# Transformer block: dilated attention, gated convolution, convolutional feed-forward, prompt and samples

A Trainium2 kernel in Tile, and a series of changes to it. Each change is traced through the code, then its result is given.

The kernel runs one block over 512 prompt tokens and 32 sample tokens, laid out as two column halves of 272, with weights streamed by DMA and the products of the input, output and feed-forward projections formed from high and low parts on the tensor engine. Python generators emit the work: `interleave` advances a main sequence of `conv_group` and `qkv` steps, a `side` generator of modulation stages and `attn_sample`, the pending `attn_prompt`, and a queue `background` of convolution taps. `qkv` leaves the sample tokens' queries, keys and values in the persistent tiles `qs`, `kn` and `vn`, and `attn_sample(j)` later reads head pairs `2 * j` and `2 * j + 1` from them. Tiles of one tag share its slots, each taking a free one, and semaphores follow from the reads and writes in the order in which the code emits them, so a read is ordered only after writes emitted before it. Attention results collect in `mixO` and convolution results in `mixA`; both are split into `mhi` and `mlo` for the output projection, and a chunked feed-forward follows.

## The inputs

The reference program's inputs, by name, type and shape:

~~~text
x_prompt: float32 [1, 512, 2048]
x_sample: float32 [8, 4, 2048]
cache_win_k: float32 [1, 8, 2048, 16, 64]
cache_win_v: float32 [1, 8, 2048, 16, 64]
state_conv_a: float32 [1, 8, 30, 1024]
state_ffn_conv: float32 [1, 8, 2, 11264]
c_prompt: float32 [1, 2048]
c_sample: float32 [8, 2048]
norm_mix_g: float32 [1, 2048]
norm_ffn_g: float32 [1, 2048]
w_ada: float32 [1, 2048, 12288]
b_ada: float32 [1, 12288]
w_in: float32 [1, 2048, 5120]
conv_a_w: float32 [1, 31, 1024]
conv_a_b: float32 [1, 1024]
ln_a_g: float32 [1, 1024]
ln_a_b: float32 [1, 1024]
q_norm_g: float32 [1, 64]
k_norm_g: float32 [1, 64]
w_out: float32 [1, 2048, 2048]
w_up: float32 [1, 2048, 11264]
ffn_conv_w: float32 [1, 3, 11264]
ffn_conv_b: float32 [1, 11264]
w_down: float32 [1, 5632, 2048]
~~~

## The kernel

This version passes the check below.

~~~python
from collections import deque
from contextlib import ExitStack
from functools import partial
from itertools import chain
import numpy as np
import concourse.bass as bass
import concourse.tile as tile
from concourse import mybir
F32 = mybir.dt.float32
F32R = mybir.dt.float32r
AF = mybir.ActivationFunctionType
ALU = mybir.AluOpType
AX = mybir.AxisListType
PSUM = bass.MemoryType.PSUM
P = 128
D = 2048
KT = D // P
SEQ = 512
DB = 8
DT = 4
HALF = 272
HP = 256
HS = 16
N_HEADS = 16
HD = 64
NP = N_HEADS // 2
DC = 1024
CT = DC // P
W_CONV = 31
D_FF = 5632
FT = D_FF // P
UT = 2 * FT
PAST = 2048
EPS = 1e-6
NEG = -1e30
PATTERNS = ((128, 1), (512, 4), (2048, 16))
NOLD = 896
NKEY = NOLD + DB * DT
USEG = 2 + SEQ
UW = USEG + DB * (2 + DT)
UN = UW - 2
CHUNK = 4
NCHUNK = FT // CHUNK
RAW_W = 3
RAW_S = 4
W_BUFS = 5
T_BUFS = 4
RATE = 2
TAPS = 5
TAPS_END = 6
SIDE2 = 4
PLAN = "a0 a1 h2 a2 h3 a3 h4 a4 h5 a5 h6 a6 a7"
SIDE3 = 1.4
ADA_STAGES = ([(q, 4 + q) for q in range(4)] + [(8, 9), (10, 11)] +
              [(12 + q, 16 + q) for q in range(4)] + [(20, 21), (22, 23)])
D2D = (PAST - DT) * DC // 8
OFF_IDENT, OFF_ONES, OFF_BLK = 0, 128, 256
OFF_HMASK = 384
C_SMALL = 392
C_ROPE = 2 * 2 * HALF
C_PM = 4 * P
C_SM = NKEY
def sample_positions():
    pos = np.arange(PAST)
    keep = (pos >= PAST - 512) | (pos % 16 < DT)
    return pos[keep]
def log_mult(delta):
    m = np.zeros(delta.shape, np.int64)
    for window, dil in PATTERNS:
        m += (delta >= 0) & (delta <= window) & (delta % dil == 0)
    return np.where(m > 0, 8.0 * np.log(np.maximum(m, 1)), NEG).astype(np.float32)
def token_positions():
    s = np.tile(PAST + np.arange(DT), DB // 2)
    return np.concatenate([np.arange(256), s, np.arange(256, 512), s])
def constants():
    small = np.zeros((P, C_SMALL), np.float32)
    small[:, OFF_IDENT:OFF_IDENT + P] = np.eye(P)
    small[:, OFF_ONES:OFF_ONES + P] = 1.0
    small[:, OFF_BLK:OFF_BLK + P] = np.kron(np.eye(2), np.ones((HD, HD)))
    rows = np.arange(P)
    small[:, OFF_HMASK:OFF_HMASK + 8] = ((rows // DT) % 8)[:, None] == np.arange(8)[None, :]
    half = HD // 2
    inv = np.float32(10000.0) ** (-np.arange(half, dtype=np.float32) / np.float32(half))
    ang = inv.astype(np.float32)[:, None] * token_positions().astype(np.float32)[None, :]
    cos, sin = np.cos(ang).astype(np.float32), np.sin(ang).astype(np.float32)
    rope = np.concatenate([np.tile(cos, (4, 1)), np.tile(np.concatenate([-sin, sin]), (2, 1))], axis=1)
    q = np.arange(P)
    pm = np.concatenate([log_mult(128 * (3 - b) + q[:, None] - q[None, :]) for b in range(4)], axis=1)
    t = rows % DT
    old = log_mult(PAST + t[:, None] - sample_positions()[None, :])
    b = rows // 16
    kb, kt = np.arange(DB * DT) // DT, np.arange(DB * DT) % DT
    new = np.where(b[:, None] == kb[None, :], log_mult(t[:, None] - kt[None, :]), np.float32(NEG))
    sm = np.concatenate([old, new], axis=1)
    return small, rope.astype(np.float32), pm.astype(np.float32), sm.astype(np.float32)
def build(ctx, tc, A):
    nc = tc.nc
    def pool(name, bufs=1, space=None, side=None, to=ctx):
        kw = {"name": name, "bufs": bufs}
        if space is not None:
            kw["space"] = space
        if side is not None:
            kw["side"] = side
        return to.enter_context(tc.tile_pool(**kw))
    pers = pool("pers")
    wp = pool("wp")
    hlp = pool("hlp")
    halfp = pool("halfp", bufs=2)
    ps_main = pool("ps_main", bufs=2, space=PSUM)
    def f32(p, shape, name, **kw):
        return p.tile(shape, F32, name=name, **kw)
    def main_ps():
        return ps_main.tile([P, 2, 512], F32, name="acc")
    def halves(t):
        return t[:, :, 0:HALF]
    def pv(t):
        return t[:, :, 0:HP]
    def sv(t):
        return t[:, :, HP:HALF]
    def sv4(t):
        return t[:, :, HP:HALF].rearrange("p c (b t) -> p c b t", t=DT)
    def strided(view, dims):
        return bass.AP(view.tensor, view.offset, [list(view.ap[0])] + dims)
    def per_batch(ap):
        return ap.rearrange("p (c b o) -> p c b o", c=2, o=1).broadcast_to([P, 2, DB // 2, DT])
    small = f32(pers, [P, C_SMALL], "small")
    nc.scalar.dma_start(small, A["c_small"])
    ident = small[:, OFF_IDENT:OFF_IDENT + P]
    ones = small[:, OFF_ONES:OFF_ONES + P]
    blk = small[:, OFF_BLK:OFF_BLK + P]
    hmask = small[:, OFF_HMASK:OFF_HMASK + 8]
    cin = f32(pers, [P, KT, 9], "cin")
    nc.scalar.dma_start(cin, A["cT"])
    params = f32(pers, [P, 96 + 2 * KT + 2], "params")
    nc.scalar.dma_start(params, A["params"])
    b_ada = params[:, 0:96]
    g_mix = params[:, 96:96 + KT]
    g_ffn = params[:, 96 + KT:96 + 2 * KT]
    cw = f32(pers, [P, CT, W_CONV + 3], "cw")
    nc.scalar.dma_start(cw, A["conv_a"])
    qkg = f32(pers, [P, 4], "qkg")
    nc.scalar.dma_start(qkg, A["qk_g"])
    eps_t = f32(pers, [P, 1], "eps_t")
    nc.vector.memset(eps_t, EPS)
    modT = f32(pers, [P, 96, 9], "modT")
    SH1, SC1, G1, SH2, SC2, G2 = (16 * i for i in range(6))
    silc = cin
    silu_ins = nc.scalar.activation(silc, cin, AF.Silu).ins
    def raw_tile():
        return wp.tile([P, 1024], F32, name="raw_s", bufs=RAW_S)
    def load_w(src):
        raw = wp.tile([P, 1024], F32, name="raw_w", bufs=RAW_W)
        ins = nc.sync.dma_start(raw, src).ins
        return raw.rearrange("p (u a m) -> p u a m", u=2, m=P), ins
    def split_w(r3):
        hi = wp.tile([P, 4, P], F32R, name="whi", bufs=3)
        lo = wp.tile([P, 4, P], F32R, name="wlo", bufs=3)
        pace[0] = split(hi, lo, r3)
        return hi, lo
    def mm3(out, whi, wlo, xhi, xlo, start, stop):
        prods = ((whi, xhi), (whi, xlo), (wlo, xhi))
        for i, (w, x) in enumerate(prods):
            for c in range(2):
                nc.tensor.matmul(out[:, c, 0:HALF], lhsT=w, rhs=x[:, c, :],
                                 start=start and i == 0, stop=stop and i == 2)
    def mm_unit(out, src, xhi, xlo, k0, start, stop):
        raw, ins = load_w(src)
        for u in range(2):
            hi, lo = split_w(raw[:, u])
            for a in range(4):
                k = 4 * u + a
                mm3(out, hi[:, a, :], lo[:, a, :], xhi[:, k0 + k], xlo[:, k0 + k],
                    start and k == 0, stop and k == 7)
        return ins
    def mm_pair_unit(outs, src, xhi, xlo, k0, start, stop):
        raw, _ = load_w(src)
        for u in range(2):
            hi, lo = split_w(raw[:, u])
            for a in range(4):
                k = 2 * u + a // 2
                mm3(outs[a % 2], hi[:, a, :], lo[:, a, :], xhi[:, k0 + k], xlo[:, k0 + k],
                    start and k == 0, stop and k == 3)
    def run(*gens):
        for g in gens:
            for _ in g:
                pass
    background = deque()
    pend = [iter(())]
    heads = set()
    pace = [None]
    def tick(n):
        for _ in range(min(n, len(background))):
            with tc.issue_after(pace[0]):
                background.popleft()()
    def interleave(main, side, rate, bg):
        due = 0.0
        for n, _ in enumerate(main):
            tick(bg)
            if n % 2:
                next(pend[0], None)
            due += rate
            while due >= 1.0:
                due -= 1.0
                next(side, None)
    def ada_stage(psp, tmp, s):
        ps = psp.tile([P, 512], F32, name="x", bufs=1)
        for kt in range(KT):
            t = raw_tile()
            nc.sync.dma_start(t, A["w_ada"][s, kt])
            for j in range(4):
                nc.tensor.matmul(ps[32 * j:32 * j + 9, 0:256], lhsT=silc[:, kt, :],
                                 rhs=t[:, 256 * j:256 * j + 256], start=kt == 0, stop=kt == KT - 1)
            yield
        st = tmp.tile([P, 256], F32, name="ast", bufs=1)
        nc.gpsimd.memset(st, 0.0)
        for j in range(4):
            nc.scalar.copy(st[32 * j:32 * j + 9, 0:256], ps[32 * j:32 * j + 9, 0:256])
        pt = psp.tile([P, 512], F32, name="m")
        for q in range(2):
            nc.tensor.transpose(pt[:, q * P:(q + 1) * P], st[:, q * P:(q + 1) * P], ident)
        pt_v = pt[:, 0:256].rearrange("p (s j x) -> p j s x", s=2, x=32)
        for u in range(2):
            t0 = 4 * ADA_STAGES[s][u]
            nc.vector.tensor_tensor(
                modT[:, t0:t0 + 4, :].rearrange("p (j s) r -> p j s r", j=2),
                pt_v[:, 2 * u:2 * u + 2, :, 0:9],
                b_ada[:, t0:t0 + 4].rearrange("p (j s o) -> p j s o", j=2, o=1).broadcast_to([P, 2, 2, 9]),
                op=ALU.add)
    def scale_fold(base, gains, k0, n):
        m = modT[:, base + k0:base + k0 + n, :]
        nc.vector.scalar_tensor_tensor(
            m, m, 1.0, gains[:, k0:k0 + n].rearrange("p (k o) -> p k o", o=1).broadcast_to([P, n, 9]),
            op0=ALU.add, op1=ALU.mult)
    def wtile(tmp):
        return tmp.tile([P, 2, HALF], F32, name="w", bufs=W_BUFS)
    def newton(dst, r, v, tmp, add, mul):
        a = wtile(tmp)
        nc.vector.scalar_tensor_tensor(a, v, add, r, op0=ALU.add, op1=ALU.mult)
        nc.vector.scalar_tensor_tensor(a, a, mul, r, op0=ALU.mult, op1=ALU.mult)
        nc.vector.scalar_tensor_tensor(dst, a, 1.5, r, op0=ALU.add, op1=ALU.mult)
    def rstd_from(ps, n, tmp, dst):
        r = wtile(tmp)
        nc.scalar.activation(r, halves(ps), AF.Ln, bias=eps_t[:, 0:1], scale=1.0 / n)
        nc.scalar.activation(r, r, AF.Exp, scale=-0.5)
        newton(dst, r, halves(ps), tmp, n * EPS, -0.5 / n)
    def sumsq(acc, src, tmp, first):
        if first:
            nc.scalar.activation(acc, src, AF.Square)
        else:
            sq = wtile(tmp)
            nc.scalar.activation(sq, src, AF.Square)
            nc.vector.tensor_tensor(acc, acc, sq, op=ALU.add)
    def ones_sum(ps, w, src, start=True, stop=True):
        for c in range(2):
            nc.tensor.matmul(ps[:, c, 0:HALF], lhsT=w, rhs=src[:, c, :], start=start, stop=stop)
    def modulated(xk, rstd, sc, sh, hi, lo, tmp):
        xn = wtile(tmp)
        nc.vector.tensor_tensor(xn, xk, rstd, op=ALU.mult)
        nc.scalar.activation(pv(xn), pv(xn), AF.Identity, bias=modT[:, sh, 0:1], scale=modT[:, sc, 0:1])
        nc.vector.tensor_tensor(sv4(xn), sv4(xn), per_batch(modT[:, sc, 1:9]), op=ALU.mult)
        nc.vector.tensor_tensor(sv4(xn), sv4(xn), per_batch(modT[:, sh, 1:9]), op=ALU.add)
        nc.scalar.copy(hi, xn)
        nc.vector.tensor_tensor(lo, xn, hi.bitcast(F32), op=ALU.subtract)
    def gated_add(dst, ps, gate, tmp):
        nc.vector.scalar_tensor_tensor(pv(dst), pv(ps), modT[:, gate, 0:1], pv(dst),
                                       op0=ALU.mult, op1=ALU.add)
        t = tmp.tile([P, 2, HS], F32, name="tg")
        nc.vector.tensor_tensor(t.rearrange("p c (b t) -> p c b t", t=DT), sv4(ps),
                                per_batch(modT[:, gate, 1:9]), op=ALU.mult)
        nc.vector.tensor_tensor(sv(dst), sv(dst), t, op=ALU.add)
    def split(hi, lo, src):
        nc.scalar.copy(hi, src)
        return nc.vector.tensor_tensor(lo, src, hi.bitcast(F32), op=ALU.subtract).ins
    def hl_tiles():
        return (hlp.tile([P, KT, 2, HALF], F32R, name="hhi"), hlp.tile([P, KT, 2, HALF], F32R, name="hlo"))
    def half_tile():
        return halfp.tile([P, 8, 2, HALF], F32, name="half")
    mid = ctx.enter_context(ExitStack())
    psm = pool("psm", bufs=3, space=PSUM, to=mid)
    with tc.issue_after(silu_ins):
        nc.scalar.preload_act_table_set("natural_log_exp_and_others")
    b1 = mid.enter_context(ExitStack())
    wk = pool("wk", bufs=4, to=b1)
    w_in = A["w_in"]
    rope = f32(wk, [P, 2, 2, HALF], "rope", bufs=1)
    pm = f32(wk, [P, C_PM], "pm", bufs=1)
    mixO = mixA = None
    qs = f32(pers, [P, NP, 2, HS], "qs")
    kn = f32(pers, [P, NP, 2, HS], "kn")
    vn = f32(pers, [P, NP, 2, HS], "vn")
    r1 = mid.enter_context(ExitStack())
    part = f32(pool("partp", to=r1, side="right"), [P, 6, 2, HALF], "part")
    def qkr_tile():
        return wk.tile([P, 2, HALF], F32, name="qkr", bufs=4)
    xh = [half_tile(), half_tile()]
    for i in range(4):
        nc.sync.dma_start(xh[i // 2][:, 4 * (i % 2):4 * (i % 2) + 4], A["xT"][:, 4 * i:4 * i + 4])
    ssum = qkr_tile()
    for k in range(KT):
        sumsq(ssum, xh[k // 8][:, k % 8], wk, k == 0)
    rstd1 = qkr_tile()
    ps = main_ps()
    ones_sum(ps, ones, ssum)
    rstd_from(ps, D, wk, rstd1)
    hhi, hlo = hl_tiles()
    nc.scalar.dma_start(rope, A["c_rope"])
    nc.scalar.dma_start(pm, A["c_pm"])
    for s in range(4):
        run(ada_stage(psm, wk, s))
        scale_fold(SC1, g_mix, 4 * s, 4)
        for k in range(4 * s, 4 * s + 4):
            modulated(xh[k // 8][:, k % 8], rstd1, SC1 + k, SH1 + k, hhi[:, k], hlo[:, k], wk)
        for i in range(3):
            pss = [main_ps(), main_ps()]
            mm_pair_unit(pss, A["w_in0"][i, s], hhi, hlo, 4 * s, True, True)
            for j in range(2):
                dst = part[:, 2 * i + j]
                if s == 0:
                    nc.scalar.copy(dst, halves(pss[j]))
                else:
                    nc.vector.tensor_tensor(dst, halves(pss[j]), dst, op=ALU.add)
    mixO = half_tile()
    def qk_tile(src, n, dst_new, hp):
        sq = wtile(wk)
        nc.scalar.activation(sq, src, AF.Square)
        qg = wtile(wk)
        for s in range(4):
            a, b = 32 * s, 32 * (s ^ 1)
            nc.scalar.copy(qg[a:a + 32], src[b:b + 32])
        r = wtile(wk)
        ss = []
        for c in range(2):
            s_ps = psm.tile([P, 512], F32, name="m")
            nc.tensor.matmul(s_ps[:, 0:HALF], lhsT=blk, rhs=sq[:, c, :], start=True, stop=True)
            nc.scalar.activation(r[:, c], s_ps[:, 0:HALF], AF.Ln, bias=eps_t[:, 0:1], scale=1.0 / HD)
            ss.append(s_ps)
        nc.scalar.activation(r, r, AF.Exp, scale=-0.5)
        for c in range(2):
            nc.vector.scalar_tensor_tensor(sq[:, c], ss[c][:, 0:HALF], HD * EPS, r[:, c], op0=ALU.add, op1=ALU.mult)
        out = qkr_tile()
        nc.vector.scalar_tensor_tensor(out, src, qkg[:, n:n + 1], rope[:, 0], op0=ALU.mult, op1=ALU.mult)
        nc.vector.scalar_tensor_tensor(qg, qg, qkg[:, 2 + n:3 + n], rope[:, 1], op0=ALU.mult, op1=ALU.mult)
        nc.vector.scalar_tensor_tensor(sq, sq, -0.5 / HD, r, op0=ALU.mult, op1=ALU.mult)
        nc.vector.scalar_tensor_tensor(r, sq, 1.5, r, op0=ALU.add, op1=ALU.mult)
        nc.vector.tensor_tensor(out, out, qg, op=ALU.add)
        nc.vector.tensor_tensor(out, out, r, op=ALU.mult)
        nc.gpsimd.tensor_copy(dst_new[:, hp], sv(out))
        return out
    def attn_prompt(hp, qr, kr, vt):
        for qi in range(4):
            n = P * (qi + 1)
            pts = []
            for par in range(2):
                rows = slice(HD * par, HD * par + HD)
                s_ps = psm.tile([P, 512], F32, name="m")
                lq = qr[rows, qi // 2, P * (qi % 2):P * (qi % 2) + P]
                if qi == 3:
                    nc.tensor.matmul(s_ps, lhsT=lq, rhs=kr[rows, :, 0:HP], start=True, stop=True)
                else:
                    n0 = min(n, HP)
                    nc.tensor.matmul(s_ps[:, 0:n0], lhsT=lq, rhs=kr[rows, 0, 0:n0], start=True, stop=True)
                    if qi == 2:
                        nc.tensor.matmul(s_ps[:, HP:n], lhsT=lq, rhs=kr[rows, 1, 0:P], start=True, stop=True)
                p = wk.tile([P, 512], F32, name="t2k", bufs=T_BUFS)
                st = wk.tile([P, 3], F32, name="st", bufs=8)
                nc.vector.tensor_tensor_reduce(p[:, 0:n], s_ps[:, 0:n], pm[:, 512 - n:512], scale=1.0,
                                               scalar=-3.0e38, op0=ALU.add, op1=ALU.max, accum_out=st[:, 0:1])
                nc.scalar.mul(st[:, 1:2], st[:, 0:1], -0.125)
                nc.scalar.activation(p[:, 0:n], p[:, 0:n], AF.Exp, bias=st[:, 1:2], scale=0.125, accum_out=st[:, 2:3])
                nc.vector.reciprocal(st[:, 0:1], st[:, 2:3])
                nc.scalar.mul(p[:, 0:n], p[:, 0:n], st[:, 0:1])
                t_ps = psm.tile([P, 512], F32, name="m")
                for kj in range(qi + 1):
                    nc.tensor.transpose(t_ps[:, P * kj:P * kj + P], p[:, P * kj:P * kj + P], ident)
                pt = wk.tile([P, 512], F32, name="t2k", bufs=T_BUFS)
                nc.scalar.copy(pt[:, 0:n], t_ps[:, 0:n])
                pts.append(pt)
            o_ps = psm.tile([P, 512], F32, name="m")
            for kj in range(qi + 1):
                for par in range(2):
                    rows = slice(HD * par, HD * par + HD)
                    nc.tensor.matmul(o_ps[rows, 0:P], lhsT=vt[:, kj, rows],
                                     rhs=pts[par][:, P * kj:P * kj + P], start=kj == 0, stop=kj == qi,
                                     skip_group_check=True)
            nc.scalar.copy(mixO[:, hp, qi // 2, P * (qi % 2):P * (qi % 2) + P], o_ps[:, 0:P])
            yield
    def project(t):
        if t < 6:
            return part[:, t]
        ps = main_ps()
        mm_unit(ps, w_in[t, 0], hhi, hlo, 0, True, False)
        yield
        mm_unit(ps, w_in[t, 1], hhi, hlo, 8, False, True)
        src = wtile(wk)
        nc.scalar.copy(src, halves(ps))
        yield
        return src
    def qkv(hp):
        src = yield from project(3 * hp)
        qr = qk_tile(src, 0, qs, hp)
        src = yield from project(3 * hp + 1)
        kr = qk_tile(src, 1, kn, hp)
        nc.scalar.dma_start(A["o_k_p"][hp], pv(kr))
        vT = yield from project(3 * hp + 2)
        nc.scalar.dma_start(A["o_v_p"][hp], pv(vT))
        nc.gpsimd.tensor_copy(vn[:, hp], sv(vT))
        run(pend[0])
        vt = wk.tile([P, 4, P], F32, name="vt", bufs=1)
        t_ps = psm.tile([P, 512], F32, name="m")
        for kj in range(4):
            nc.tensor.transpose(t_ps[:, P * kj:P * kj + P],
                                vT[:, kj // 2, P * (kj % 2):P * (kj % 2) + P], ident)
        nc.scalar.copy(vt.rearrange("p a b -> p (a b)"), t_ps)
        pend[0] = attn_prompt(hp, qr, kr, vt)
        heads.add(hp)
        yield
    def finish_attention():
        yield from pend[0]
    def ada_rest(stages, psp, tmp):
        for s in stages:
            yield from ada_stage(psp, tmp, s)
    def gate_tile(ps_g):
        sig = wtile(wk)
        sig_ins = nc.scalar.activation(sig, halves(ps_g), AF.Sigmoid).ins
        with tc.issue_after(sig_ins):
            nc.scalar.preload_act_table_set("natural_log_exp_and_others")
        return sig
    def conv_tile(i, ps_v, sig):
        g_p = r2p.tile([P, 30 + SEQ], F32, name="g_p", bufs=2)
        g_s = r2p.tile([P, DB, 30 + DT], F32, name="g_s", bufs=2)
        nc.gpsimd.memset(g_p[:, 0:30], 0.0)
        nc.scalar.dma_start(g_s, A["state_a"][i])
        nc.vector.tensor_tensor(g_p[:, 30:].rearrange("p (c n) -> p c n", c=2), pv(ps_v), pv(sig), op=ALU.mult)
        nc.vector.tensor_tensor(g_s.rearrange("p (c b) w -> p c b w", c=2)[:, :, :, 30:],
                                sv4(ps_v), sv4(sig), op=ALU.mult)
        acc = mixA[:, i]
        pa = pv(acc)
        def win(j):
            return g_p[:, j:j + SEQ].rearrange("p (c n) -> p c n", c=2)
        def tap(j):
            nc.vector.scalar_tensor_tensor(pa, win(j), cw[:, i, j:j + 1], pa, op0=ALU.mult, op1=ALU.add)
        def sample(c):
            pr = wk.tile([P, 4, DT, W_CONV + 1], F32, name="t2k", bufs=T_BUFS)
            win_s = strided(g_s[:, 4 * c:4 * c + 4, :], [[30 + DT, 4], [1, DT], [1, W_CONV]])
            taps = cw[:, i, 0:W_CONV].rearrange("p (a o j) -> p a o j", a=1, o=1).broadcast_to([P, 4, DT, W_CONV])
            nc.vector.tensor_tensor(pr[:, :, :, 0:W_CONV], win_s, taps, op=ALU.mult)
            nc.vector.tensor_reduce(sv4(acc)[:, c], pr[:, :, :, 0:W_CONV], axis=AX.X, op=ALU.add)
            if c:
                nc.vector.tensor_scalar(sv(acc), sv(acc), cw[:, i, W_CONV:W_CONV + 1], None, op0=ALU.add)
                nc.scalar.dma_start(A["o_ca_s"][i], g_s)
        nc.scalar.activation(pa, win(0), AF.Identity, bias=cw[:, i, W_CONV:W_CONV + 1], scale=cw[:, i, 0:1])
        nc.scalar.dma_start(A["o_ca_p"][i], g_p[:, SEQ:])
        background.extend(partial(sample, c) for c in range(2))
        background.extend(partial(tap, j) for j in range(1, W_CONV))
    def conv_group(i):
        sig = None
        for t in (1, 0):
            ps = main_ps()
            for h in range(2):
                mm_unit(ps, w_in[24 + 2 * i + t, h], hhi, hlo, 8 * h, h == 0, h == 1)
                if h and t:
                    sig = gate_tile(ps)
                elif h:
                    conv_tile(i, ps, sig)
                yield
    hk = NOLD // 2
    def attn_sample(j):
        while not {2 * j, 2 * j + 1} <= heads and j < 3:
            yield
        qb = r2p.tile([P, DB, 2, 32], F32, name="qb")
        nc.gpsimd.memset(qb, 0.0)
        for n in range(2):
            for par in range(2):
                rows = slice(HD * par, HD * par + HD)
                for o in range(2):
                    col = 16 * o + (2 * n + par) * DT
                    nc.gpsimd.tensor_copy(qb.rearrange("p (b o) n x -> p b o n x", o=2)[rows, :, o, n, col:col + DT],
                                          qs[rows, 2 * j + n].rearrange("p c (b o t) -> p (c b) o t", o=2, t=DT)[:, :, o])
        p = r2p.tile([P, NKEY], F32, name="p")
        st = wk.tile([P, 6], F32, name="sst", bufs=2)
        for h in range(2):
            w = hk + 32 * h
            s_ps = psm.tile([P, 512], F32, name="x", bufs=1)
            for o in range(2):
                for n in range(2):
                    ks = []
                    for u in range(2):
                        t = raw_tile()
                        nc.sync.dma_start(t[:, 0:2 * hk], A["kT_c"][j, h, o, n, u])
                        ks += [t[:, 0:hk], t[:, hk:2 * hk]]
                    for g in range(4):
                        nc.tensor.matmul(s_ps[32 * g:32 * g + 32, 0:hk], lhsT=qb[:, 2 * g + o, n, :],
                                         rhs=ks[g], start=o == 0 and n == 0, stop=o == 1 and n == 1,
                                         skip_group_check=True)
                    if h:
                        for g in range(4):
                            nc.tensor.matmul(s_ps[32 * g:32 * g + 32, hk:w], lhsT=qb[:, 2 * g + o, n, :],
                                             rhs=kn[:, 2 * j + n].rearrange("p c n -> p (c n)"),
                                             start=False, stop=o == 1 and n == 1, skip_group_check=True)
                yield
            nc.vector.tensor_tensor_reduce(p[:, h * hk:h * hk + w], s_ps[:, 0:w], smk[:, h * hk:h * hk + w], scale=1.0,
                                           scalar=st[:, 0:1] if h else -3.0e38, op0=ALU.add, op1=ALU.max,
                                           accum_out=st[:, 2 * h:2 * h + 1])
        nc.vector.tensor_scalar(st[:, 3:4], st[:, 2:3], -0.125, None, op0=ALU.mult)
        nc.scalar.activation(p, p, AF.Exp, bias=st[:, 3:4], scale=0.125, accum_out=st[:, 4:5])
        nc.vector.reciprocal(st[:, 5:6], st[:, 4:5])
        nc.vector.tensor_scalar(p, p, st[:, 5:6], None, op0=ALU.mult)
        yield
        o_ps = psm.tile([P, 512], F32, name="x", bufs=1)
        for kt in range(8):
            w = P if kt < 7 else 32
            if kt == 4:
                vnew = r2p.tile([DB * DT, 2, 256], F32, name="vnew")
                t_ps = psm.tile([P, 512], F32, name="m")
                for n in range(2):
                    nc.tensor.transpose(t_ps[0:32, P * n:P * n + P], vn[:, 2 * j + n].rearrange("p c n -> p (c n)"), ident)
                for n in range(2):
                    nc.scalar.copy(vnew[:, n], t_ps[0:32, 0:256])
            if kt % 4 == 0:
                t_ps = psm.tile([P, 512], F32, name="m")
                for q in range(4):
                    wq = P if kt + q < 7 else 32
                    nc.tensor.transpose(t_ps[0:wq, P * q:P * q + P], p[:, P * (kt + q):P * (kt + q) + wq], ident)
                pT = wk.tile([P, 512], F32, name="t2k", bufs=T_BUFS)
                if kt == 0:
                    nc.scalar.copy(pT, t_ps)
                else:
                    nc.scalar.copy(pT[:, 0:384], t_ps[:, 0:384])
                    nc.scalar.copy(pT[0:32, 384:512], t_ps[0:32, 384:512])
            rhs = []
            for u in range(2):
                if kt < 7:
                    t = raw_tile()
                    nc.sync.dma_start(t, A["v_c"][j, kt, u])
                    rhs += [t[:, 0:512], t[:, 512:1024]]
                else:
                    rhs += [vnew.rearrange("p a b -> p (a b)")] * 2
            for g in range(4):
                c0 = P * (kt % 4) + 32 * g
                nc.tensor.matmul(o_ps[32 * g:32 * g + 32, :], lhsT=pT[0:w, c0:c0 + 32], rhs=rhs[g],
                                 start=kt == 0, stop=kt == 7)
            yield
        om = wk.tile([P, 8, HD], F32, name="t2k", bufs=T_BUFS)
        nc.vector.tensor_tensor(om, o_ps.rearrange("p (h d) -> p h d", d=HD),
                                hmask.rearrange("p (h o) -> p h o", o=1).broadcast_to([P, 8, HD]), op=ALU.mult)
        od = wk.tile([P, HD], F32, name="t2k", bufs=T_BUFS)
        nc.vector.tensor_reduce(od, om.rearrange("p h d -> p d h"), axis=AX.X, op=ALU.add)
        t_ps = psm.tile([P, 512], F32, name="m")
        nc.tensor.transpose(t_ps[0:HD, 0:P], od, ident)
        src = t_ps[0:HD, 0:P].rearrange("p (c b n r t) -> p c b n r t", c=2, n=2, r=2, t=DT)
        for n in range(2):
            for par in range(2):
                nc.scalar.copy(sv4(mixO[HD * par:HD * par + HD, 2 * j + n]), src[:, :, :, n, par, :])
        yield
    run(qkv(0), qkv(1))
    r1.close()
    mixA = half_tile()
    r2 = mid.enter_context(ExitStack())
    r2p = pool("r2", to=r2, side="right")
    smk = f32(r2p, [P, C_SM], "smk")
    nc.scalar.dma_start(smk, A["c_sm"])
    side = chain(ada_rest(range(4, 6), psm, wk), attn_sample(0), ada_rest(range(6, 8), psm, wk), attn_sample(1),
                 ada_rest(range(8, 10), psm, wk), attn_sample(2))
    interleave(chain.from_iterable(conv_group(int(k[1])) if k[0] == "a" else qkv(int(k[1])) for k in PLAN.split()),
               side, RATE, TAPS)
    run(side)
    side = attn_sample(3)
    for n, _ in enumerate(qkv(7)):
        tick(TAPS_END)
        next(pend[0], None)
        if n > 3:
            for _ in range(4):
                next(side)
    tick(len(background))
    ps = main_ps()
    for i in range(CT):
        ones_sum(ps, ones, mixA[:, i], start=i == 0, stop=i == CT - 1)
    mean = wtile(wk)
    nc.scalar.activation(mean, halves(ps), AF.Copy, scale=-1.0 / DC)
    ps = main_ps()
    for i in range(CT):
        nc.vector.tensor_tensor(mixA[:, i], mixA[:, i], mean, op=ALU.add)
        sq = wtile(wk)
        nc.scalar.activation(sq, mixA[:, i], AF.Square)
        ones_sum(ps, ones, sq, start=i == 0, stop=i == CT - 1)
    rstd = wtile(wk)
    rstd_from(ps, DC, wk, rstd)
    mhi, mlo = hl_tiles()
    for i in range(CT):
        nc.vector.tensor_tensor(mixA[:, i], mixA[:, i], rstd, op=ALU.mult)
        silu_ins = nc.scalar.activation(mixA[:, i], mixA[:, i], AF.Silu, bias=cw[:, i, W_CONV + 2:W_CONV + 3],
                                        scale=cw[:, i, W_CONV + 1:W_CONV + 2]).ins
        split(mhi[:, i], mlo[:, i], mixA[:, i])
    with tc.issue_after(silu_ins):
        nc.scalar.preload_act_table_set("natural_log_exp_and_others")
    x2 = [half_tile()]
    nc.scalar.dma_start(x2[0], A["xT"][:, 0:8])
    def gated(m, ps, tmp):
        gated_add(x2[m // 8][:, m % 8], ps, G1 + m, tmp)
    def first_pair(h, tmp):
        pss = [main_ps(), main_ps()]
        for q in range(2):
            mm_pair_unit(pss, A["w_out0"][2 * h + q], mhi, mlo, 8 * h + 4 * q, q == 0, q == 1)
            yield
        for j in range(2):
            gated(j, pss[j], tmp)
    def conv_half():
        yield from first_pair(0, wk)
        for m in range(2, 8):
            ps = main_ps()
            mm_unit(ps, A["w_out"][m, 0], mhi, mlo, 0, True, True)
            gated(m, ps, wk)
            yield
    side = chain(finish_attention(), side)
    interleave(conv_half(), side, SIDE2, 0)
    run(side)
    scale_fold(SC2, g_ffn, 0, KT)
    nc.scalar.dma_start(A["o_k_n"], kn)
    nc.scalar.dma_start(A["o_v_n"], vn)
    for i in range(CT):
        split(mhi[:, 8 + i], mlo[:, 8 + i], mixO[:, i])
    r2.close()
    b1.close()
    o1 = mid.enter_context(ExitStack())
    op = pool("op", bufs=4, to=o1)
    x2.append(half_tile())
    nc.scalar.dma_start(x2[1], A["xT"][:, 8:16])
    ssum2 = op.tile([P, 2, HALF], F32, name="ssum", bufs=1)
    def rest():
        yield from first_pair(1, op)
        for m in range(2):
            sumsq(ssum2, x2[0][:, m], op, m == 0)
        for m in range(2, KT):
            ps = main_ps()
            for h in range(1 if m < 8 else 0, 2):
                mm_unit(ps, A["w_out"][m, h], mhi, mlo, 8 * h, h == 0 or m < 8, h == 1)
                yield
            gated(m, ps, op)
            sumsq(ssum2, x2[m // 8][:, m % 8], op, False)
    side = ada_rest(range(10, 12), psm, op)
    interleave(rest(), side, SIDE3, 0)
    run(side)
    rstd2 = op.tile([P, 2, HALF], F32, name="rstd", bufs=1)
    ps = main_ps()
    ones_sum(ps, ones, ssum2)
    rstd_from(ps, D, op, rstd2)
    h2hi, h2lo = hl_tiles()
    for k in range(KT):
        modulated(x2[k // 8][:, k % 8], rstd2, SC2 + k, SH2 + k, h2hi[:, k], h2lo[:, k], op)
    mid.close()
    fs = ctx.enter_context(ExitStack())
    psf = pool("psf", bufs=2, space=PSUM, to=fs)
    fp = pool("fp", bufs=1, to=fs)
    fw = f32(fp, [P, UT, 4], "fw")
    nc.scalar.dma_start(fw, A["ffn_conv"])
    copies = [(n, b, i) for n in "kv" for b in range(DB) for i in range(8)]
    turn = [0]
    def ffn_ps():
        turn[0] += 1
        if turn[0] % 2:
            return main_ps()
        return psf.tile([P, 2, 512], F32, name="acc2")
    def shift_cache(ins, n=1):
        for _ in range(n):
            if copies:
                name, b, i = copies.pop(0)
                with tc.issue_after(ins):
                    nc.sync.dma_start(
                        A[f"o_{name}_s"][b, i * D2D:(i + 1) * D2D].rearrange("(p f) -> p f", p=P),
                        A[f"cache_{name}"][b, DT * DC + i * D2D:DT * DC + (i + 1) * D2D].rearrange("(p f) -> p f", p=P))
    def up_conv(m, st_in, tails, slot, ps=None):
        if ps is None:
            ps = ffn_ps()
            for h in range(2):
                ins = mm_unit(ps, A["w_up"][m, h], h2hi, h2lo, 8 * h, h == 0, h == 1)
                if h:
                    shift_cache(ins)
        us = fp.tile([P, UW], F32, name="us", bufs=2)
        seg = us[:, USEG:].rearrange("p (b w) -> p b w", w=2 + DT)
        nc.gpsimd.memset(us[:, 0:2], 0.0)
        nc.gpsimd.tensor_copy(seg[:, :, 0:2], st_in[:, slot])
        nc.scalar.copy(us[:, 2:USEG].rearrange("p (c n) -> p c n", c=2), pv(ps))
        nc.scalar.copy(us[:, USEG:].rearrange("p (c b w) -> p c b w", c=2, w=2 + DT)[:, :, :, 2:], sv4(ps))
        nc.gpsimd.tensor_copy(tails[:, slot, 0, :], us[:, SEQ:SEQ + 2])
        nc.gpsimd.tensor_copy(tails[:, slot, 1:9, :], seg[:, :, DT:DT + 2])
        acc = fp.tile([P, UN], F32, name="ca", bufs=2)
        nc.scalar.activation(acc, us[:, 0:UN], AF.Identity, bias=fw[:, m, 3:4], scale=fw[:, m, 0:1])
        for j in (1, 2):
            nc.vector.scalar_tensor_tensor(acc, us[:, j:j + UN], fw[:, m, j:j + 1], acc, op0=ALU.mult, op1=ALU.add)
        return acc
    acts = {}
    def up_pair(f, st_in, tails, j):
        pss = (None, None)
        if f == 0:
            pss = (ffn_ps(), ffn_ps())
            for q in range(4):
                mm_pair_unit(pss, A["w_up0"][q], h2hi, h2lo, 4 * q, q == 0, q == 3)
        gt = up_conv(f, st_in, tails, 2 * j, pss[0])
        vl = up_conv(FT + f, st_in, tails, 2 * j + 1, pss[1])
        nc.scalar.activation(gt, gt, AF.Silu)
        a = fp.tile([P, 2, HALF], F32, name="a", bufs=1)
        nc.vector.tensor_tensor(pv(a), gt[:, 0:SEQ].rearrange("p (c n) -> p c n", c=2),
                                vl[:, 0:SEQ].rearrange("p (c n) -> p c n", c=2), op=ALU.mult)
        def smp(t):
            return strided(t[:, USEG:UN], [[24, 2], [6, 4], [1, DT]])
        nc.vector.tensor_tensor(sv4(a), smp(gt), smp(vl), op=ALU.mult)
        hi = fp.tile([P, 2, HALF], F32R, name="ahi", bufs=6)
        lo = fp.tile([P, 2, HALF], F32R, name="alo", bufs=6)
        split(hi, lo, a)
        acts[f] = (hi, lo)
    def down(c, last):
        for mp in range(8):
            raw, ins = load_w(A["w_down"][c, mp])
            if mp % 2:
                shift_cache(ins)
            for j in range(2):
                m = 2 * mp + j
                hi, lo = split_w(raw[:, j])
                ps = ffn_ps()
                for k in range(CHUNK):
                    ahi, alo = acts[CHUNK * c + k]
                    mm3(ps, hi[:, k, :], lo[:, k, :], ahi, alo, k == 0, k == CHUNK - 1)
                xm = x2[m // 8][:, m % 8]
                gated_add(xm, ps, G2 + m, fp)
                if last:
                    nc.scalar.dma_start(A["o_y"][m], xm)
    for c in range(NCHUNK):
        st_in = fp.tile([P, 2 * CHUNK, DB, 2], F32, name="st_in", bufs=2)
        nc.scalar.dma_start(st_in, A["state_f"][c])
        tails = fp.tile([P, 2 * CHUNK, 9, 2], F32, name="tails", bufs=2)
        for j in range(CHUNK):
            up_pair(CHUNK * c + j, st_in, tails, j)
            if c and j == 1:
                down(c - 1, False)
        nc.scalar.dma_start(A["o_fc"][c], tails)
    down(NCHUNK - 1, True)
    assert not copies
def tok(xp, xs):
    s = xs.reshape(DB * DT, -1)
    return np.concatenate([xp[0:256], s[0:16], xp[256:512], s[16:32]], axis=0)
def untok(y):
    p = np.concatenate([y[0:256], y[272:528]], axis=0)
    s = np.concatenate([y[256:272], y[528:544]], axis=0)
    return p, s
def chan(a, n):
    return np.asarray(a).reshape(n, P).T
def kernel(**inputs):
    import concourse.bacc as _bacc
    from concourse.bass_utils import run_bass_kernel_spmd as _run
    I = {k: np.asarray(v) for k, v in inputs.items()}
    small, rope, pm, sm = constants()
    def units(w, tiles):
        a = w.reshape(2, 8, P, -1, P)
        a = a.transpose(3, 0, 2, 1, 4)
        return np.ascontiguousarray(a[tiles].reshape(len(tiles), 2, P, 8 * P))
    xT = np.ascontiguousarray(tok(I["x_prompt"][0], I["x_sample"]).T.reshape(KT, P, 2, HALF).transpose(1, 0, 2, 3))
    c9 = np.concatenate([I["c_prompt"], I["c_sample"]], axis=0)
    cT = np.ascontiguousarray(c9.T.reshape(KT, P, 9).transpose(1, 0, 2))
    params = np.concatenate([chan(I["b_ada"][0], 96), chan(I["norm_mix_g"][0], KT), chan(I["norm_ffn_g"][0], KT),
                             np.zeros((P, 2), np.float32)], axis=1)
    conv_a = np.concatenate([I["conv_a_w"][0], I["conv_a_b"], I["ln_a_g"], I["ln_a_b"]], axis=0)
    conv_a = np.ascontiguousarray(conv_a.T.reshape(CT, P, W_CONV + 3).transpose(1, 0, 2))
    ffn_conv = np.concatenate([I["ffn_conv_w"][0], I["ffn_conv_b"]], axis=0)
    ffn_conv = np.ascontiguousarray(ffn_conv.T.reshape(UT, P, 4).transpose(1, 0, 2))
    qk_g = np.stack([np.tile(np.roll(g, s), 2) for s in (0, HD // 2) for g in (I["q_norm_g"][0], I["k_norm_g"][0])],
                    axis=1)
    def pair_units(w, pairs):
        a = w.reshape(4, 4, P, -1, P)[:, :, :, pairs]
        return np.ascontiguousarray(a.transpose(3, 0, 2, 1, 4, 5).reshape(len(pairs), 4, P, 8 * P))
    a_tiles = [t for i in range(CT) for t in (i, CT + i)]
    qkv_tiles = [16 + 8 * n + hp for hp in range(NP) for n in range(3)]
    w_in = units(I["w_in"][0], np.array(qkv_tiles + a_tiles))
    w_in0 = pair_units(I["w_in"][0], np.array(qkv_tiles[:6]).reshape(3, 2))
    w_out0 = pair_units(I["w_out"][0], np.array([[0, 1]]))[0]
    w_up0 = pair_units(I["w_up"][0], np.array([[0, FT]]))[0]
    w_ada = I["w_ada"][0].reshape(KT, P, 24, 512)[:, :, np.array(ADA_STAGES)]
    w_ada = np.ascontiguousarray(w_ada.transpose(2, 0, 1, 3, 4).reshape(len(ADA_STAGES), KT, P, 1024))
    w_out = units(I["w_out"][0], np.arange(16))
    w_up = units(I["w_up"][0], np.arange(UT))
    w_down = I["w_down"][0].reshape(NCHUNK, CHUNK, P, 8, 2, P).transpose(0, 3, 2, 4, 1, 5)
    w_down = np.ascontiguousarray(w_down.reshape(NCHUNK, 8, P, 8 * P))
    sa = I["state_conv_a"][0].transpose(2, 0, 1).reshape(CT, P, DB, 30)
    state_a = np.zeros((CT, P, DB, 30 + DT), np.float32)
    state_a[..., 0:30] = sa
    sf = I["state_ffn_conv"][0].transpose(2, 0, 1).reshape(2, NCHUNK, CHUNK, P, DB, 2)
    state_f = np.ascontiguousarray(sf.transpose(1, 3, 2, 0, 4, 5).reshape(NCHUNK, P, 2 * CHUNK, DB, 2))
    pos = sample_positions()
    kc, vc = I["cache_win_k"][0], I["cache_win_v"][0]
    kT_c = kc[:, pos].transpose(0, 2, 3, 1).reshape(DB, 4, 2, P, 2, NOLD // 2)
    kT_c = kT_c.reshape(2, 2, 2, 4, 2, P, 2, NOLD // 2)
    kT_c = np.ascontiguousarray(kT_c.transpose(3, 6, 2, 4, 0, 5, 1, 7).reshape(4, 2, 2, 2, 2, P, NOLD))
    v_c = vc[:, pos].reshape(2, 4, 7, P, 4, 256)
    v_c = np.ascontiguousarray(v_c.transpose(4, 2, 0, 3, 1, 5).reshape(4, 7, 2, P, 4 * 256))
    arrays = {
        "c_small": small, "c_rope": rope.reshape(P, 2, 2, HALF), "c_pm": pm, "c_sm": sm,
        "xT": xT, "cT": cT, "params": params, "conv_a": conv_a, "ffn_conv": ffn_conv, "qk_g": qk_g,
        "w_ada": w_ada, "w_in": w_in, "w_in0": w_in0, "w_out0": w_out0, "w_up0": w_up0, "w_out": w_out, "w_up": w_up, "w_down": w_down,
        "state_a": state_a, "state_f": state_f, "kT_c": kT_c, "v_c": v_c,
        "cache_k": kc.reshape(DB, PAST * DC), "cache_v": vc.reshape(DB, PAST * DC),
    }
    arrays = {k: np.ascontiguousarray(v) for k, v in arrays.items()}
    outs = {
        "o_y": (KT, P, 2, HALF), "o_k_p": (NP, P, 2, HP), "o_v_p": (NP, P, 2, HP),
        "o_k_n": (P, NP, 2, HS), "o_v_n": (P, NP, 2, HS),
        "o_ca_p": (CT, P, 30), "o_ca_s": (CT, P, DB, 30 + DT),
        "o_fc": (NCHUNK, P, 2 * CHUNK, 9, 2),
        "o_k_s": (DB, (PAST - DT) * DC), "o_v_s": (DB, (PAST - DT) * DC),
    }
    nc = _bacc.Bacc("TRN2", target_bir_lowering=False, num_devices=1)
    aps = {k: nc.dram_tensor(k, a.shape, mybir.dt.from_np(a.dtype), kind="ExternalInput").ap()
           for k, a in arrays.items()}
    for k, s in outs.items():
        aps[k] = nc.dram_tensor(k, s, F32, kind="ExternalOutput").ap()
    with tile.TileContext(nc, schedule_with_timeline_sim=True) as tc, ExitStack() as ctx:
        build(ctx, tc, aps)
    r = _run(nc, [arrays], core_ids=[0]).results[0]
    R = {k: np.asarray(r[k]) for k in outs}
    yp, ys = untok(R["o_y"].reshape(D, 2 * HALF).T)
    def heads(a):
        return np.ascontiguousarray(a.reshape(DC, SEQ).T.reshape(1, 1, SEQ, N_HEADS, HD))
    def new_rows(a):
        return a.reshape(2, HD, NP, DB, DT).transpose(3, 4, 2, 0, 1).reshape(DB, DT, N_HEADS, HD)
    def window(old, new):
        return np.concatenate([old.reshape(DB, PAST - DT, N_HEADS, HD), new_rows(new)], axis=1)[None]
    fc = R["o_fc"].reshape(NCHUNK, P, CHUNK, 2, 9, 2).transpose(4, 5, 3, 0, 2, 1).reshape(9, 2, 2 * D_FF)
    return (
        np.ascontiguousarray(yp)[None], np.ascontiguousarray(ys).reshape(DB, DT, D),
        heads(R["o_k_p"]), heads(R["o_v_p"]),
        np.ascontiguousarray(R["o_ca_p"].reshape(DC, 30).T)[None, None],
        np.ascontiguousarray(fc[0])[None, None],
        window(R["o_k_s"], R["o_k_n"]), window(R["o_v_s"], R["o_v_n"]),
        np.ascontiguousarray(R["o_ca_s"].reshape(DC, DB, 30 + DT)[:, :, DT:].transpose(1, 2, 0))[None],
        np.ascontiguousarray(fc[1:9])[None],
    )
~~~

## The check

Each version is built for the chip and then run in the instruction-level simulator with its race detector on. The run must end, and the outputs must be finite and agree with the reference within bounds. A version can fail by a data race (a PSUM bank conflict among them), a semaphore race, a deadlock, NaN or inf, wrong values, a read of memory that it has not written, or a refusal by the build. The simulator fills memory that was never written with NaN and refuses most reads of bytes that still belong to an earlier tile. Tile gives a tile its slot at its first write; tiles of one tag take their slots in the order in which the code first writes them, while other ready work may be reordered; a deadlock over slots is found when the kernel is built.

## Change 1, to the kernel above

~~~diff
--- before.py
+++ after.py
@@ -45,11 +45,11 @@
 RAW_S = 4
 W_BUFS = 5
 T_BUFS = 4
-RATE = 2
-TAPS = 5
+RATE = 1.85
+TAPS = 4
 TAPS_END = 6
 SIDE2 = 4
-PLAN = "a0 a1 h2 a2 h3 a3 h4 a4 h5 a5 h6 a6 a7"
+PLAN = "a0 h2 a1 h3 a2 h4 a3 h5 a4 h6 a5 a6 a7"
 SIDE3 = 1.4
 ADA_STAGES = ([(q, 4 + q) for q in range(4)] + [(8, 9), (10, 11)] +
               [(12 + q, 16 + q) for q in range(4)] + [(20, 21), (22, 23)])
@@ -155,7 +155,7 @@
     def split_w(r3):
         hi = wp.tile([P, 4, P], F32R, name="whi", bufs=3)
         lo = wp.tile([P, 4, P], F32R, name="wlo", bufs=3)
-        pace[0] = split(hi, lo, r3)
+        split(hi, lo, r3)
         return hi, lo
     def mm3(out, whi, wlo, xhi, xlo, start, stop):
         prods = ((whi, xhi), (whi, xlo), (wlo, xhi))
@@ -187,11 +187,9 @@
     background = deque()
     pend = [iter(())]
     heads = set()
-    pace = [None]
     def tick(n):
         for _ in range(min(n, len(background))):
-            with tc.issue_after(pace[0]):
-                background.popleft()()
+            background.popleft()()
     def interleave(main, side, rate, bg):
         due = 0.0
         for n, _ in enumerate(main):
@@ -270,7 +268,7 @@
         nc.vector.tensor_tensor(sv(dst), sv(dst), t, op=ALU.add)
     def split(hi, lo, src):
         nc.scalar.copy(hi, src)
-        return nc.vector.tensor_tensor(lo, src, hi.bitcast(F32), op=ALU.subtract).ins
+        nc.vector.tensor_tensor(lo, src, hi.bitcast(F32), op=ALU.subtract)
     def hl_tiles():
         return (hlp.tile([P, KT, 2, HALF], F32R, name="hhi"), hlp.tile([P, KT, 2, HALF], F32R, name="hlo"))
     def half_tile():
@@ -365,10 +363,10 @@
                 st = wk.tile([P, 3], F32, name="st", bufs=8)
                 nc.vector.tensor_tensor_reduce(p[:, 0:n], s_ps[:, 0:n], pm[:, 512 - n:512], scale=1.0,
                                                scalar=-3.0e38, op0=ALU.add, op1=ALU.max, accum_out=st[:, 0:1])
-                nc.scalar.mul(st[:, 1:2], st[:, 0:1], -0.125)
+                nc.vector.tensor_scalar(st[:, 1:2], st[:, 0:1], -0.125, None, op0=ALU.mult)
                 nc.scalar.activation(p[:, 0:n], p[:, 0:n], AF.Exp, bias=st[:, 1:2], scale=0.125, accum_out=st[:, 2:3])
                 nc.vector.reciprocal(st[:, 0:1], st[:, 2:3])
-                nc.scalar.mul(p[:, 0:n], p[:, 0:n], st[:, 0:1])
+                nc.vector.tensor_scalar(p[:, 0:n], p[:, 0:n], st[:, 0:1], None, op0=ALU.mult)
                 t_ps = psm.tile([P, 512], F32, name="m")
                 for kj in range(qi + 1):
                     nc.tensor.transpose(t_ps[:, P * kj:P * kj + P], p[:, P * kj:P * kj + P], ident)
~~~

The change reorders `PLAN`, lowers `RATE` and `TAPS`, drops the `pace` ordering around background work, and moves two softmax scalings in `attn_prompt` from the scalar to the vector engine. Two things are to be checked: whether all background work on a `g_p` tile is emitted before `conv_tile` two groups later writes that slot, and whether `attn_sample` reads `qs`, `kn` and `vn` only after `qkv` writes them.

`conv_tile` appends 2 `sample` and 30 `tap` closures, 32 in all, to the FIFO `background`; `interleave` pops `TAPS = 4` after each main step. `conv_group` has 4 steps and calls `conv_tile` in the last, before that step's `tick(bg)`; `qkv` has 7 steps. For `a0` to `a4` an `h` entry follows, so 4 + 28 = 32 closures leave before the next group. After `a5` the pops are 4, then 16 in `a6`, then 12 in the first three steps of `a7`: 32. Group 5's work is all emitted when group 7 takes its `g_p` slot, one of two.

`attn_sample(0)` follows `run(qkv(0), qkv(1))`. For `j` of 1 and 2 the generator yields until `heads` holds both indices, and `heads.add(hp)` stands after the three writes. `attn_sample(3)` starts at `n` = 4 of `qkv(7)`, past the `qs` and `kn` copies of pair 7. Its `kt == 4` read of `vn` falls in its tenth `next(side)`, at `n` = 6, after the `vn` copy. The moved scalings keep their operands in `st` and `p`, ordered by tracked dependencies.

Verdict: it passes the check.

Result: the version passed the check.

## Change 2, on top of change 1

~~~diff
--- before.py
+++ after.py
@@ -45,7 +45,7 @@
 RAW_S = 4
 W_BUFS = 5
 T_BUFS = 4
-RATE = 1.85
+RATE = 2
 TAPS = 4
 TAPS_END = 6
 SIDE2 = 4
@@ -465,6 +465,12 @@
     def attn_sample(j):
         while not {2 * j, 2 * j + 1} <= heads and j < 3:
             yield
+        vnew = r2p.tile([DB * DT, 2, 256], F32, name="vnew")
+        t_ps = psm.tile([P, 512], F32, name="m")
+        for n in range(2):
+            nc.tensor.transpose(t_ps[0:32, P * n:P * n + P], vn[:, 2 * j + n].rearrange("p c n -> p (c n)"), ident)
+        for n in range(2):
+            nc.scalar.copy(vnew[:, n], t_ps[0:32, 0:256])
         qb = r2p.tile([P, DB, 2, 32], F32, name="qb")
         nc.gpsimd.memset(qb, 0.0)
         for n in range(2):
@@ -507,13 +513,6 @@
         o_ps = psm.tile([P, 512], F32, name="x", bufs=1)
         for kt in range(8):
             w = P if kt < 7 else 32
-            if kt == 4:
-                vnew = r2p.tile([DB * DT, 2, 256], F32, name="vnew")
-                t_ps = psm.tile([P, 512], F32, name="m")
-                for n in range(2):
-                    nc.tensor.transpose(t_ps[0:32, P * n:P * n + P], vn[:, 2 * j + n].rearrange("p c n -> p (c n)"), ident)
-                for n in range(2):
-                    nc.scalar.copy(vnew[:, n], t_ps[0:32, 0:256])
             if kt % 4 == 0:
                 t_ps = psm.tile([P, 512], F32, name="m")
                 for q in range(4):
~~~

The change sets `RATE` to 2 and moves the building of `vnew` from the `kt == 4` step of `attn_sample` to just after its wait on `heads`. Two things are to be checked: whether the single `vnew` slot is free of its last reader when the next `attn_sample` writes it, and whether `vn` holds head pairs `2 * j` and `2 * j + 1` when `attn_sample` transposes them, for every `j`.

`r2p` gives a tag one buffer by default, so each `vnew` reuses the same slot. Its last readers are the `kt` = 7 matmuls into `o_ps`. `chain` exhausts one `attn_sample` before the next begins, and `run(side)` ends the third before `side = attn_sample(3)`. Every reader is emitted ahead of the next write, so the slot is released in time.

`while not {2 * j, 2 * j + 1} <= heads and j < 3:` guards `j` = 0, 1 and 2, but for `j` = 3 it is false at once. Each `project` in `qkv(7)` yields twice: `n` = 0 and 1 for the query, 2 and 3 for the key, 4 and 5 for the value. The first `next(side)` comes at `n` = 4, when the value projection has done one `mm_unit` of two.

At that point the transposes read `vn[:, 6]` and `vn[:, 7]`. `nc.gpsimd.tensor_copy(vn[:, hp], sv(vT))` for pair 7 is emitted only after `n` = 5, so the read of `vn[:, 7]` has no write to wait for. Columns 128 to 255 of `t_ps[0:32, 0:256]` come from memory never written, and half of what the copies into `vnew` read is NaN.

Verdict: it produces NaN or inf.

Result: the version produced NaN or inf.

~~~text
NonfiniteError: m_8502 has 4096 nan elements, 50%
~~~

## Change 3, to the kernel above

~~~diff
--- before.py
+++ after.py
@@ -510,12 +510,13 @@
         for kt in range(8):
             w = P if kt < 7 else 32
             if kt == 4:
-                vnew = r2p.tile([DB * DT, 2, 256], F32, name="vnew")
+                while not {2 * j, 2 * j + 1} <= heads:
+                    yield
+                vnew = r2p.tile([DB * DT, 1, 256], F32, name="vnew")
                 t_ps = psm.tile([P, 512], F32, name="m")
                 for n in range(2):
                     nc.tensor.transpose(t_ps[0:32, P * n:P * n + P], vn[:, 2 * j + n].rearrange("p c n -> p (c n)"), ident)
-                for n in range(2):
-                    nc.scalar.copy(vnew[:, n], t_ps[0:32, 0:256])
+                nc.scalar.copy(vnew[:, 0], t_ps[0:32, 0:256])
             if kt % 4 == 0:
                 t_ps = psm.tile([P, 512], F32, name="m")
                 for q in range(4):
@@ -534,7 +535,7 @@
                     nc.sync.dma_start(t, A["v_c"][j, kt, u])
                     rhs += [t[:, 0:512], t[:, 512:1024]]
                 else:
-                    rhs += [vnew.rearrange("p a b -> p (a b)")] * 2
+                    rhs += [vnew.broadcast_to([DB * DT, 2, 256])] * 2
             for g in range(4):
                 c0 = P * (kt % 4) + 32 * g
                 nc.tensor.matmul(o_ps[32 * g:32 * g + 32, :], lhsT=pT[0:w, c0:c0 + 32], rhs=rhs[g],
~~~

The change stores one copy of the new values in `vnew`, feeds it to the last matmuls through a broadcast view, and adds a wait on `heads` at `kt == 4`. Two things are to be checked: whether the broadcast `rhs` gives the `o_ps` matmul the same 512 columns in the same order, and whether the wait ends for every `j` under the loops that drive `attn_sample`.

In the version it starts from, both copies `vnew[:, n]` take the same source `t_ps[0:32, 0:256]`, so column `256 * a + b` holds value `b` for either `a`. The view `vnew.broadcast_to([DB * DT, 2, 256])` walks the single block twice with a step of 0 on the middle dimension, 256 contiguous values each time. Its 2 × 256 = 512 columns arrive in that same order on the same 32 partitions. `attn_prompt` already feeds a two-dimensional free pattern, `kr[rows, :, 0:HP]`, into 512 flat columns of `s_ps`. A repeated read writes nothing, and `o_ps` still names each output once.

`heads` only grows. For `j` of 0, 1 and 2 the wait at the top of `attn_sample` has already required both indices, so the second test passes without a yield. For `j` = 3, the calls at `n` = 4 and 5 of `qkv(7)` consume 8 yields: 4 for scores, 1 after the softmax, `kt` 0 to 2. The `kt == 4` test comes in the tenth call, at `n` = 6, after `heads.add(hp)` for 7; index 6 was added by `h6`. No step is added and the wait ends at once.

Verdict: it passes the check.

Result: the version passed the check.
